# Bias-table product padded to all 128 partitions, and the GpSimd weight-split order in the attention step loop

A Trainium2 kernel in raw Bass, reviewed for correctness before it was run.

## The reference

~~~python
import jax, jax.numpy as jnp
from jax import lax
import numpy as np
D_MODEL = 1024
BATCH = 1
SEQ = 512
DEPTH = 1
HEAD_DIM = 64
MOBA_HEADS = 8
MOBA_BLOCK = 256
MOBA_TOPK = 3
SWA_Q_HEADS = 8
SWA_KV_HEADS = 2
SWA_WINDOW = 128
N_REL_BUCKETS = 32
REL_MAX_DISTANCE = 2048
D_FF = 4 * D_MODEL
Q_CHUNK = 128
NORM_EPS = 1e-6
MOBA_WIDTH = MOBA_HEADS * HEAD_DIM
SWA_Q_WIDTH = SWA_Q_HEADS * HEAD_DIM
SWA_KV_WIDTH = SWA_KV_HEADS * HEAD_DIM
N_ATTN_HEADS = MOBA_HEADS + SWA_Q_HEADS
IN_WIDTH = 3 * MOBA_WIDTH + SWA_Q_WIDTH + 2 * SWA_KV_WIDTH + 2 * D_MODEL
kernel_name = "hybrid_moba_swa_gated_block"
def rms_norm(x, g):
    xf = x.astype(jnp.float32)
    y = xf * lax.rsqrt(jnp.mean(xf * xf, axis=-1, keepdims=True) + NORM_EPS)
    return (y * g.astype(jnp.float32)).astype(x.dtype)
def rel_bucket(dist):
    n = jnp.maximum(dist, 0)
    exact = N_REL_BUCKETS // 2
    nf = jnp.maximum(n, 1).astype(jnp.float32)
    large = exact + (jnp.log(nf / exact) / np.float32(np.log(REL_MAX_DISTANCE / exact))
                     * (N_REL_BUCKETS - exact)).astype(jnp.int32)
    large = jnp.minimum(large, N_REL_BUCKETS - 1)
    return jnp.where(n < exact, n, large)
def moba_attention(q, k, v, bias_table):
    B, H, S, hd = q.shape
    nb = -(-S // MOBA_BLOCK)
    pad = nb * MOBA_BLOCK - S
    kp = jnp.pad(k, ((0, 0), (0, 0), (0, pad), (0, 0)))
    vp = jnp.pad(v, ((0, 0), (0, 0), (0, pad), (0, 0)))
    kb = kp.reshape(B, H, nb, MOBA_BLOCK, hd)
    vb = vp.reshape(B, H, nb, MOBA_BLOCK, hd)
    kmean = jnp.mean(kb.astype(jnp.float32), axis=3)
    gate = jnp.einsum('bhsd,bhnd->bhsn', q.astype(jnp.float32), kmean)
    qblk = jnp.arange(S) // MOBA_BLOCK
    past = jnp.arange(nb)[None, :] < qblk[:, None]
    gate = jnp.where(past[None, None], gate, -jnp.inf)
    n_sel = min(MOBA_TOPK, nb)
    _, sel = lax.top_k(gate, n_sel)
    sel_valid = sel < qblk[None, None, :, None]
    scale = HEAD_DIM ** -0.5
    n_chunks = S // Q_CHUNK
    q_c = q.reshape(B, H, n_chunks, Q_CHUNK, hd).transpose(2, 0, 1, 3, 4)
    sel_c = sel.reshape(B, H, n_chunks, Q_CHUNK, n_sel).transpose(2, 0, 1, 3, 4)
    val_c = sel_valid.reshape(B, H, n_chunks, Q_CHUNK, n_sel).transpose(2, 0, 1, 3, 4)
    b_ix = jnp.arange(B)[:, None, None, None]
    h_ix = jnp.arange(H)[None, :, None, None]
    h5 = jnp.arange(H)[None, :, None, None, None]
    offs = jnp.arange(MOBA_BLOCK)
    bias_t = bias_table.T.astype(jnp.float32)
    n_past = n_sel * MOBA_BLOCK
    def chunk(args):
        c, qc, sc, vc = args
        qpos = c * Q_CHUNK + jnp.arange(Q_CHUNK)
        kg = kb[b_ix, h_ix, sc]
        vg = vb[b_ix, h_ix, sc]
        lp = jnp.einsum('bhqd,bhqnkd->bhqnk', qc, kg).astype(jnp.float32) * scale
        kpos_p = sc[..., None] * MOBA_BLOCK + offs
        lp = lp + bias_t[h5, rel_bucket(qpos[None, None, :, None, None] - kpos_p)]
        lp = jnp.where(vc[..., None], lp, -jnp.inf)
        ob = (c * Q_CHUNK) // MOBA_BLOCK
        ko = lax.dynamic_index_in_dim(kb, ob, axis=2, keepdims=False)
        vo = lax.dynamic_index_in_dim(vb, ob, axis=2, keepdims=False)
        lo = jnp.einsum('bhqd,bhkd->bhqk', qc, ko).astype(jnp.float32) * scale
        d_o = qpos[:, None] - (ob * MOBA_BLOCK + offs)[None, :]
        lo = lo + bias_t[:, rel_bucket(d_o)][None]
        lo = jnp.where((d_o >= 0)[None, None], lo, -jnp.inf)
        logits = jnp.concatenate([lp.reshape(B, H, Q_CHUNK, n_past), lo], axis=-1)
        p = jax.nn.softmax(logits, axis=-1)
        out = (jnp.einsum('bhqk,bhqkd->bhqd', p[..., :n_past].astype(vg.dtype),
                          vg.reshape(B, H, Q_CHUNK, n_past, hd))
               + jnp.einsum('bhqk,bhkd->bhqd', p[..., n_past:].astype(vo.dtype), vo))
        return out.astype(q.dtype)
    outs = lax.map(chunk, (jnp.arange(n_chunks), q_c, sel_c, val_c))
    return outs.transpose(1, 2, 0, 3, 4).reshape(B, H, S, hd)
def swa_attention(q, k, v, sinks, bias_table):
    B, HQ, S, hd = q.shape
    HKV = k.shape[1]
    G = HQ // HKV
    W = SWA_WINDOW
    nb = S // W
    qb = q.reshape(B, HKV, G, nb, W, hd)
    kb = k.reshape(B, HKV, nb, W, hd)
    vb = v.reshape(B, HKV, nb, W, hd)
    zpad = ((0, 0), (0, 0), (1, 0), (0, 0), (0, 0))
    kband = jnp.concatenate([jnp.pad(kb, zpad)[:, :, :-1], kb], axis=3)
    vband = jnp.concatenate([jnp.pad(vb, zpad)[:, :, :-1], vb], axis=3)
    scale = HEAD_DIM ** -0.5
    logits = jnp.einsum('bkgnqd,bkncd->bkgnqc', qb, kband).astype(jnp.float32) * scale
    kj = jnp.arange(2 * W) - W
    dist = jnp.arange(W)[:, None] - kj[None, :]
    bias = bias_table.T.astype(jnp.float32)[:, rel_bucket(dist)].reshape(HKV, G, 1, W, 2 * W)
    in_win = (dist >= 0) & (dist < W)
    real = (jnp.arange(nb)[:, None] * W + kj[None, :]) >= 0
    mask = in_win[None] & real[:, None, :]
    logits = jnp.where(mask, logits + bias, -jnp.inf)
    sink = jnp.broadcast_to(sinks.astype(jnp.float32).reshape(1, HKV, G, 1, 1, 1),
                            logits.shape[:-1] + (1,))
    p = jax.nn.softmax(jnp.concatenate([logits, sink], axis=-1), axis=-1)[..., :-1]
    out = jnp.einsum('bkgnqc,bkncd->bkgnqd', p.astype(vband.dtype), vband)
    return out.reshape(B, HQ, S, hd).astype(q.dtype)
def _heads(t, n):
    B, S, _ = t.shape
    return t.reshape(B, S, n, HEAD_DIM).transpose(0, 2, 1, 3)
def _merge_heads(t):
    B, H, S, hd = t.shape
    return t.transpose(0, 2, 1, 3).reshape(B, S, H * hd)
def setup_inputs(seed: int = 0) -> dict:
    key = jax.random.key(seed)
    ks = jax.random.split(key, 20)
    f32 = jnp.float32
    nrm = lambda k, shape, s: jax.random.normal(k, shape, f32) * s
    return {
        "x": nrm(ks[0], (BATCH, SEQ, D_MODEL), 1.0),
        "rel_bias": nrm(ks[1], (N_REL_BUCKETS, N_ATTN_HEADS), 0.5),
        "g_mix": 1.0 + nrm(ks[2], (DEPTH, D_MODEL), 0.02),
        "w_in": nrm(ks[3], (DEPTH, D_MODEL, IN_WIDTH), D_MODEL ** -0.5),
        "b_gate": nrm(ks[4], (DEPTH, 2 * D_MODEL), 0.02),
        "q_norm_a": 1.0 + nrm(ks[5], (DEPTH, HEAD_DIM), 0.02),
        "k_norm_a": 1.0 + nrm(ks[6], (DEPTH, HEAD_DIM), 0.02),
        "q_norm_b": 1.0 + nrm(ks[7], (DEPTH, HEAD_DIM), 0.02),
        "k_norm_b": 1.0 + nrm(ks[8], (DEPTH, HEAD_DIM), 0.02),
        "sinks": nrm(ks[9], (DEPTH, SWA_Q_HEADS), 0.5),
        "w_branch_a": nrm(ks[10], (DEPTH, MOBA_WIDTH, D_MODEL), MOBA_WIDTH ** -0.5),
        "w_branch_b": nrm(ks[11], (DEPTH, SWA_Q_WIDTH, D_MODEL), SWA_Q_WIDTH ** -0.5),
        "w_out": nrm(ks[12], (DEPTH, D_MODEL, D_MODEL), D_MODEL ** -0.5),
        "g_ffn": 1.0 + nrm(ks[13], (DEPTH, D_MODEL), 0.02),
        "w_ff1": nrm(ks[14], (DEPTH, D_MODEL, D_FF), D_MODEL ** -0.5),
        "w_ff2": nrm(ks[15], (DEPTH, D_FF, D_MODEL), D_FF ** -0.5),
    }
def reference(x, rel_bias, g_mix, w_in, b_gate, q_norm_a, k_norm_a, q_norm_b, k_norm_b,
              sinks, w_branch_a, w_branch_b, w_out, g_ffn, w_ff1, w_ff2):
    bias_a = rel_bias[:, :MOBA_HEADS]
    bias_b = rel_bias[:, MOBA_HEADS:]
    splits = np.cumsum([MOBA_WIDTH, MOBA_WIDTH, MOBA_WIDTH, SWA_Q_WIDTH,
                        SWA_KV_WIDTH, SWA_KV_WIDTH, D_MODEL]).tolist()
    for l in range(DEPTH):
        h = rms_norm(x, g_mix[l])
        proj = h @ w_in[l]
        qa, ka, va, qb, kb, vb, ga, gb = jnp.split(proj, splits, axis=-1)
        qa = rms_norm(_heads(qa, MOBA_HEADS), q_norm_a[l])
        ka = rms_norm(_heads(ka, MOBA_HEADS), k_norm_a[l])
        va = _heads(va, MOBA_HEADS)
        qb = rms_norm(_heads(qb, SWA_Q_HEADS), q_norm_b[l])
        kb = rms_norm(_heads(kb, SWA_KV_HEADS), k_norm_b[l])
        vb = _heads(vb, SWA_KV_HEADS)
        ya = _merge_heads(moba_attention(qa, ka, va, bias_a))
        yb = _merge_heads(swa_attention(qb, kb, vb, sinks[l], bias_b))
        gate_a = jax.nn.sigmoid((ga + b_gate[l, :D_MODEL]).astype(jnp.float32)).astype(x.dtype)
        gate_b = jax.nn.sigmoid((gb + b_gate[l, D_MODEL:]).astype(jnp.float32)).astype(x.dtype)
        merged = gate_a * (ya @ w_branch_a[l]) + gate_b * (yb @ w_branch_b[l])
        x = x + merged @ w_out[l]
        h2 = rms_norm(x, g_ffn[l])
        x = x + jnp.square(jax.nn.relu(h2 @ w_ff1[l])) @ w_ff2[l]
    return x
_drawn_inputs = setup_inputs
def setup_inputs(seed=0):
    import zlib
    import numpy as np
    out = dict(_drawn_inputs(seed))
    spreads = {}
    factors = {'g_mix': 8.0,
     'b_gate': 8.0,
     'q_norm_a': 8.0,
     'k_norm_a': 8.0,
     'q_norm_b': 8.0,
     'k_norm_b': 8.0,
     'sinks': 29.841,
     'g_ffn': 8.669}
    for name, (base, spread) in spreads.items():
        noise = np.random.default_rng([zlib.crc32(name.encode()), seed]).standard_normal(out[name].shape)
        drawn = base * np.exp(spread * noise) if base else spread * noise
        out[name] = __import__('jax').numpy.asarray(drawn.astype(out[name].dtype))
    for name, factor in factors.items():
        out[name] = (out[name] * factor).astype(out[name].dtype)
    return out
~~~

## The kernel before

This version passed the check below.

Parts that the change does not touch are left out, as marked.

~~~python
import numpy as np
import concourse.bass as bass
from concourse import mybir
from contextlib import ExitStack
D, S, HD, DFF = 1024, 512, 64, 4096
P = 128
KT = D // P
QT = S // P
NBUCKET, MAXDIST, WINDOW = 32, 2048, 128
EPS = 1e-6
MASK = -1e30
NH = 16
N_QKV, N_GATE, N_BRANCH, N_OUT = 18, 16, 8, 8
G_GATE = N_QKV
G_BRANCH = G_GATE + N_GATE
G_OUT = G_BRANCH + N_BRANCH
G_FF = G_OUT + N_OUT
CHUNKS, TILES = 8, 4
N_FF = CHUNKS * TILES
G_DOWN = G_FF + N_FF
N_SLABS = G_DOWN + N_FF
LATE = G_BRANCH + 2
AHEAD = 7
RAW, WS = 4, 2
FIRST = 4
WARM_UP = 10
N_VA = 4
QKV_KIND = ["va"] * N_VA + ["k", "q", "q", "q", "q"] + ["k", "q"] * 4 + ["v"]
QKV_TILE = [None] * N_VA + [0, 1, 2, 3, 4] + [5, 9, 6, 10, 7, 11, 8, 12] + [0]
FIRST_A = 9
Y_B, Y_A = 1, 9
C_MIX, C_FFN, C_BGATE, C_NORM, C_SINK, N_PAR = 0, 8, 16, 32, 36, 44
T_A, T_B, N_TAB = 0, 640, 1024
B11, B12, B21, B22 = range(4)
PRODUCTS = 7
X_BANK, Z_BANK, Y_BANK = 0, 2, 4
BANK_OF = [X_BANK, Z_BANK, Y_BANK, X_BANK, Z_BANK, Y_BANK, Z_BANK]
READ_LAST = [3, 6, 5, 0, 1, 2, 4]
OPENS = (0, 1, 2)
SUM_OF = [None, 1, 3, 0, 3, 1, 2]
SLOT = [0, 1, 2, 3, 0, 1, 2]
FREED_BY = [4, 5, 6, 3, 0, 1, 2]
LAST_FREED_BY = [4, None, None, 3, 5, 6, 0]
U_ORDER = [0, 4, 1, 2, 3, 5, 6]
LAST_UNITS = [0, 3, 1, 2, 4, 5, 6]
LAST_HALF = 7
T_UNITS, B_UNITS = (1, 2, 4, 6), (0, 3, 5)
LAST_T_UNITS, LAST_B_UNITS = (1, 6), (0, 2, 3, 4, 5)
STEPS = 4 * NH // 2
def norm_column(slab):
    return C_NORM + (0 if slab < FIRST_A else 2) + (QKV_KIND[slab] == "q")
def build(nc, x_t, slabs, params, table, onehot, tab_dram, out):
    F32, R = mybir.dt.float32, mybir.dt.float32r
    ALU, ACT = mybir.AluOpType, mybir.ActivationFunctionType
    ctx = ExitStack()
    with ctx:
        def sb(name, shape, dt):
            return ctx.enter_context(nc.sbuf_tensor(name, shape, dt))
# ... lines 59 to 62 left out
        def sem(name):
            return ctx.enter_context(nc.semaphore(name))
# ... lines 65 to 68 left out
        qk_hi, qk_hi_again = two("qk_hi", [P, 13, S])
        qk_lo, qk_lo_again = two("qk_lo", [P, 13, S])
        v_parts = sb("v_parts", [P, 5, D], R)
        vb_parts = v_parts[:, 0, :].rearrange("p (r a d) -> p r a d", r=QT, a=4)
# ... lines 73 to 87 left out
        softmax = sb("softmax", [P, 3, 8], F32)
        neg, den, rec = (softmax[:, j, :] for j in range(3))
        r_col = softmax[:, 0, 0:QT]
        diagonal = store[:, 12, 0:P]
        bank = [ctx.enter_context(nc.psum_tensor(f"bank{i}", [P, 512], F32)) for i in range(8)]
        xsq = [store[:, j, :] for j in (8, 9, 10, 11)]
        x_sum = store[:, 12, :]
        x_sum_hi, x_sum_lo = pt_hi[:, 2, :], pt_hi[:, 3, :]
        mean_ones = pt_lo[:, 1, P:P + 1]
        r_inv_sq = store[:, 11, :]
        r_root, r_root_sq = store[:, 6, :], store[:, 10, :]
        sq, mean_sq = [store[:, j, :] for j in (14, 3)], [store[:, j, :] for j in (15, 0)]
        root, root_sq = [store[:, j, :] for j in (8, 1)], [store[:, j, :] for j in (7, 2)]
        fix = store[:, 9, :]
        pre = [store[:, 13, :], store[:, 5, :]]
        sq_hi, sq_lo = [pt_hi[:, j, :] for j in (0, 1)], [pt_lo[:, j, :] for j in (0, 2)]
        pre_v = store[:, 10, :]
        tab = bias_m[0:NH, 0:2, :].rearrange("p a n -> p (a n)")
        hot = probs[0:NBUCKET + 1, 0:2, :].rearrange("p a n -> p (a n)")
        tabw = probs[0:NBUCKET + 1, 2, 0:NH]
        hot_tile = [QKV_TILE[15], QKV_TILE[16]]
        hot_r = [qk_hi[0:NBUCKET + 1, t, :] for t in hot_tile]
        tabw_hi, tabw_lo = (qk_lo[0:NBUCKET + 1, QKV_TILE[16], NH * j:NH * (j + 1)] for j in range(2))
        tmp_a, tmp_b = probs[:, 0, :], probs[:, 1, :]
        def flat(block):
            return block.rearrange("p a n -> p (a n)")
        v_block = [v_parts[:, j, :] for j in range(5)]
        raw_b = [flat(bias_m[:, 0:2, :]), flat(bias_m[:, 2:4, :]),
                 flat(qk_hi_again[:, 8:10, :]), flat(qk_hi_again[:, 10:12, :])]
        t_1, t_2 = flat(qk_lo_again[:, 8:10, :]), flat(qk_lo_again[:, 10:12, :])
        unit_from = [raw_b[B11], t_2, t_1, raw_b[B21], raw_b[B12], raw_b[B22], t_2]
        unit_hi = v_block[0:4]
        unit_lo = [v_block[4], flat(pt_hi[:, 0:2, :]), flat(pt_hi[:, 2:4, :]), flat(pt_lo[:, 0:2, :])]
        slab_2, slab_3 = (G_FF + 2) % WS, (G_FF + 3) % WS
        last_from = unit_from[:6] + [raw_b[B11]]
        last_hi = [unit_hi[0], w_hi[:, slab_2, :], w_hi[:, slab_3, :], unit_hi[3], unit_hi[1], unit_hi[2], unit_hi[0]]
        last_lo = [unit_lo[0], w_lo[:, slab_2, :], w_lo[:, slab_3, :], unit_lo[3], unit_lo[1], unit_lo[2], unit_lo[0]]
        def w_slot(k, c):
            return last_hi[k] if isinstance(c, int) and c == CHUNKS - 1 and k in (1, 2) else None
        def unit_at(k, c):
            if isinstance(c, int) and c == CHUNKS - 1:
                return last_from[k], last_hi[k], last_lo[k]
            return unit_from[k], unit_hi[SLOT[k]], unit_lo[SLOT[k]]
        u_raw = probs
# ... lines 132 to 144 left out
        x_arrived = [sem(f"x_arrived{i}") for i in range(KT)]
        par_arrived = sem("par_arrived")
        tab_arrived = sem("tab_arrived")
        tab_stored = sem("tab_stored")
        bias_arrived = [sem(f"bias_arrived{i}") for i in range(4)]
        out_stored = sem("out_stored")
        const_ready, ident_ready = sem("const_ready"), sem("ident_ready")
        par_ready = sem("par_ready")
        w_hi_ready, w_lo_ready = sem("w_hi_ready"), sem("w_lo_ready")
        slab_done = sem("slab_done")
        acc_read = sem("acc_read")
        x_hi_ready, x_lo_ready = sem("x_hi_ready"), sem("x_lo_ready")
        xsq_ready, xsum_ready = sem("xsq_ready"), sem("xsum_ready")
        va_hi_ready, va_lo_ready = sem("va_hi_ready"), sem("va_lo_ready")
        r_col_ready = sem("r_col_ready")
        xsum_hi_ready, xsum_lo_ready = sem("xsum_hi_ready"), sem("xsum_lo_ready")
        first_arrived = [sem("first_arrived0"), sem("first_arrived1")]
        first_ready = sem("first_ready")
        rest_ready = sem("rest_ready")
        ms_done, ms_ready, r_root_ready, r_ready = (sem(n) for n in ("ms_done", "ms_ready", "r_root_ready", "r_ready"))
        tab_done, tab_copied = sem("tab_done"), sem("tab_copied")
        hot_ready, tabw_hi_ready, tabw_lo_ready = sem("hot_ready"), sem("tabw_hi_ready"), sem("tabw_lo_ready")
        pre_ready, pre_v_ready = sem("pre_ready"), sem("pre_v_ready")
        sq_ready, ss_done, ss_read = sem("sq_ready"), sem("ss_done"), sem("ss_read")
        sq_lo_ready = sem("sq_lo_ready")
        root_ready, fix_ready = sem("root_ready"), sem("fix_ready")
        qk_hi_ready, qk_lo_ready = sem("qk_hi_ready"), sem("qk_lo_ready")
        vt_done, v_hi_ready, v_lo_ready = sem("vt_done"), sem("v_hi_ready"), sem("v_lo_ready")
        scores_done, max_ready = sem("scores_done"), sem("max_ready")
        sink_ready, exp_ready = sem("sink_ready"), sem("exp_ready")
        rec_ready, probs_ready = sem("rec_ready"), sem("probs_ready")
        pt_done, pt_hi_ready, pt_lo_ready = sem("pt_done"), sem("pt_hi_ready"), sem("pt_lo_ready")
        pv_done, y_part_ready, y_sum_ready = sem("pv_done"), sem("y_part_ready"), sem("y_sum_ready")
        y_hi_ready, y_lo_ready = sem("y_hi_ready"), sem("y_lo_ready")
        gate_ready = sem("gate_ready")
        part_ready, m_ready = sem("part_ready"), sem("m_ready")
        m_hi_ready, m_lo_ready = sem("m_hi_ready"), sem("m_lo_ready")
        x2_arrived = [sem(f"x2_arrived{i}") for i in range(KT)]
        x1_hi_ready, x1_lo_ready = sem("x1_hi_ready"), sem("x1_lo_ready")
        x1t_done, x1_rows_ready = sem("x1t_done"), sem("x1_rows_ready")
        ms2_ready, r2_ready = sem("ms2_ready"), sem("r2_ready")
        relu_ready, u_ready, s_ready = sem("relu_ready"), sem("u_ready"), sem("s_ready")
        u_hi_ready, u_lo_ready = sem("u_hi_ready"), sem("u_lo_ready")
# ... lines 188 to 203 left out
        N_QK, N_V = qk_count(N_QKV), v_count(N_QKV)
        LAST_Q, LAST_V = N_QKV - 2, N_QKV - 1
# ... lines 206 to 212 left out
        HEADS = [slice(0, HD), slice(HD, P)]
# ... lines 214 to 225 left out
        SCORE_GROUPS = [(0, 1), (2, 3), (4, 5, 6), (7, 8, 9), (10, 11, 12), (13, 14, 15)]
# ... lines 227 to 278 left out
        HALVES = [slice(0, S // 2), slice(S // 2, S)]
# ... lines 280 to 288 left out
        def _(sp):
# ... lines 290 to 306 left out
            for k in range(KT):
# ... lines 308 to 310 left out
                sp.dma_start(store[:, k, :], x_t[k]).then_inc(x_arrived[k], 16)
            sp.dma_start(hot, onehot).then_inc(tab_arrived, 16)
            sp.dma_start(tabw[0:NBUCKET, :], table).then_inc(tab_arrived, 16)
            def load_down(b, src):
                sp.dma_start(raw_b[b], src).then_inc(b_arrived[b], 16)
# ... lines 316 to 320 left out
            for g in range(2, G_FF + AHEAD):
# ... lines 322 to 334 left out
                if G_OUT + 5 <= g < G_OUT + 9:
                    if g == G_OUT + 5:
                        sp.wait_ge(max_ready, 2 * STEPS)
                        sp.wait_ge(slab_done, G_OUT)
                    b = (B11, B12, B22, B21)[g - G_OUT - 5]
# ... lines 340 to 353 left out
                reload(B12, product_done, product_count(4, 1, c), c)
                reload(B22, b_lo_ready, c * 3 + 3, c)
                reload(B21, t_lo_ready, c * 4 + 4, c)
            with sp.Fori(0, CHUNKS - 2) as c:
                loads(c, range(AHEAD, AHEAD + TILES))
            loads(CHUNKS - 2, [AHEAD])
            def store_part(count, j, m, part):
                sp.wait_ge(out_ready, count)
                at = slice(S * (j % 2) + part.start, S * (j % 2) + part.stop)
                sp.dma_start(out[tokens(j, m)][:, at], sums[j][m][:, part]).then_inc(out_stored, 16)
            for n, (j, m) in enumerate([(j, m) for j in (0, 3, 1, 2) for m in range(2)][:-1]):
                store_part(n + 1, j, m, slice(0, S))
            for h, part in enumerate(HALVES):
                store_part(8 + h, 2, 1, part)
            sp.wait_ge(out_stored, 16 * 9)
        @block.gpsimd
        def _(pool):
            pool.memset(ident[:, :], 0.0).then_inc(ident_ready, 1)
            pool.wait_ge(ident_ready, 1)
            pool.affine_select(out=ident[:, :], in_=ident[:, :], compare_op=ALU.not_equal, fill=1.0,
                               base=0, pattern=[[-1, P]], channel_multiplier=1).then_inc(ident_ready, 1)
            pool.wait_ge(arrived[0], 16)
            pool.wait_ge(w_hi_ready, 1)
            pool.tensor_scalar(w_hi[:, 0, FIRST * P:D], w_raw[:, 0, FIRST * P:D], 1.0, 0.0,
                               ALU.mult, ALU.add).then_inc(w_hi_ready, 1)
            def split_lo(g, count):
                pool.wait_ge(w_hi_ready, count)
                pool.tensor_tensor(w_lo[:, g % WS, :], w_raw[:, g % RAW, :],
                                   w_hi[:, g % WS, :].bitcast(F32), ALU.subtract).then_inc(w_lo_ready, 1)
            def qk_split_lo(g):
                t, n = QKV_TILE[g], qk_count(g)
                pool.wait_ge(qk_hi_ready, n + 1)
                pool.tensor_tensor(qk_lo[:, t, :], pre[n % 2], qk_hi[:, t, :].bitcast(F32),
                                   ALU.subtract).then_inc(qk_lo_ready, 1)
            def normalise(step):
                for u, i, e, qt in units(step):
                    n = P * key_tiles(i, qt)[1]
                    pool.wait_ge(rec_ready, step + 1)
                    pool.tensor_scalar(probs[:, u % 4, 0:n], probs[:, u % 4, 0:n], rec[:, u % 8:u % 8 + 1], 1.0,
                                       ALU.mult, ALU.mult).then_inc(probs_ready, 1)
            def y_lo(p):
                pool.wait_ge(y_hi_ready, p + 1)
                pool.tensor_tensor(qk_lo[:, y_tile(p), :], y_both[:, :], qk_hi[:, y_tile(p), :].bitcast(F32),
                                   ALU.subtract).then_inc(y_lo_ready, 1)
            pool.wait_ge(w_lo_ready, 3)
            for s in range(4, G_GATE + 2):
                if s == 5:
                    pool.wait_ge(r_col_ready, 1)
                split_lo(s, s + 3)
                if s - 4 >= N_VA:
                    qk_split_lo(s - 4)
            for step in range(STEPS + 1):
                if step >= 1:
                    normalise(step - 1)
                if step == 4:
                    qk_split_lo(LAST_Q)
                if step >= 3 and step % 2:
                    s = G_GATE + 2 + (step - 3) // 2
                    split_lo(s, s + 3)
                if step >= 8 and step % 4 == 0:
                    y_lo(step // 4 - 2)
            split_lo(G_BRANCH + 1, G_BRANCH + 4)
            split_lo(LATE + 1, LATE + 4)
            for g in range(LATE + 2, G_FF + 3):
                split_lo(g, g + 3)
            def up_lo(j, c):
                split_lo(G_FF + j, c * TILES + (G_FF + j + 3))
            def down_lo(k, c):
                from_, high, low = unit_at(k, c)
                pool.wait_ge(unit_hi_ready, unit_count(k, c))
                pool.tensor_tensor(low, from_, high.bitcast(F32), ALU.subtract).then_inc(b_lo_ready, 1)
            def chunk_lows(c):
                down_lo(0, c)
                up_lo(3, c)
                up_lo(4, c)
                down_lo(3, c)
                up_lo(5, c)
                up_lo(6, c)
                down_lo(5, c)
            def last_lows(c):
                down_lo(0, c)
                up_lo(3, c)
                pool.wait_ge(s_ready, c * 4 + 4)
                down_lo(2, c)
                pool.wait_ge(u_lo_ready, u_count(2, c))
                down_lo(3, c)
                down_lo(4, c)
                pool.wait_ge(u_lo_ready, u_count(3, c))
                down_lo(5, c)
            with pool.Fori(0, CHUNKS - 1) as c:
                chunk_lows(c)
            last_lows(CHUNKS - 1)
        @block.scalar
        def _(act):
            def split_hi(g, c=0):
                act.wait_ge(arrived[g % RAW], 16 * (g // RAW + 1) + c * (16 * TILES // RAW))
                if g >= WS:
                    act.wait_ge(slab_done, c * TILES + (g - WS + 1))
                act.activation(w_hi[:, g % WS, :], w_raw[:, g % RAW, :], ACT.Copy).then_inc(w_hi_ready, 1)
            def hi_part(g, part, loaded):
                act.wait_ge(loaded, 16)
                act.activation(w_hi[:, g, part], w_raw[:, g, part], ACT.Copy).then_inc(w_hi_ready, 1)
            load_first(act, 0)
            act.preload_act_table_set("natural_log_exp_and_others")
# ... lines 458 to 487 left out
            def qkv_hi(g):
                n, t = qk_count(g), QKV_TILE[g]
                act.wait_ge(pre_ready, n + 1)
                if t in hot_tile:
                    act.wait_ge(tab_done, 2)
                act.activation(qk_hi[:, t, :], pre[n % 2], ACT.Copy).then_inc(qk_hi_ready, 1)
            def v_hi(g):
                act.wait_ge(vt_done, v_count(g) + 1)
                act.activation(vb_parts[:, :, 0::2, :],
                               bank[5][:, :].rearrange("p (t e d) -> p t e d", t=QT, e=2),
                               ACT.Copy).then_inc(v_hi_ready, 1)
            def qkv_root(g):
                n = qk_count(g)
                act.wait_ge(ss_read, n + 1)
                if n >= 2:
                    act.wait_ge(fix_ready, 2 * (n - 1))
                power(root[n % 2], root_sq[n % 2], mean_sq[n % 2], root_ready, 3 * n + 3)
            def va_hi(r):
                act.wait_ge(slab_done, N_VA)
                act.wait_ge(r_col_ready, r + 1)
                act.activation(va_hi_part[r], va_tile(r), ACT.Copy,
                               scale=r_col[:, r:r + 1]).then_inc(va_hi_ready, 1)
            split_hi(3)
            split_hi(4)
            act.wait_ge(ms_ready, 1)
            power(r_root, r_root_sq, r_inv_sq, r_root_ready, 3)
            split_hi(5)
            for r in range(QT):
                va_hi(r)
            def table_hi():
                act.wait_ge(tab_arrived, 32)
                act.wait_ge(const_ready, 3)
                act.activation(tabw_hi, tabw, ACT.Copy).then_inc(tabw_hi_ready, 1)
                for h in range(2):
                    act.activation(hot_r[h], hot[:, S * h:S * h + S], ACT.Copy).then_inc(hot_ready, 1)
            for g in range(N_VA, N_QKV):
                split_hi(g + 2)
                if g == 7:
                    table_hi()
                if not is_v(g):
                    qkv_square(g)
                if g - 2 >= N_VA:
                    qkv_hi(g - 2)
                if N_VA <= g - 1 < LAST_Q:
                    qkv_root(g - 1)
            def exps(step):
                for u, i, e, qt in units(step):
                    n = P * key_tiles(i, qt)[1]
                    if i < 8:
                        if u >= 4:
                            act.wait_ge(pt_done, u - 3)
                        act.activation(probs[:, u % 4, n:n + 1], par[:, C_SINK + i:C_SINK + i + 1],
                                       ACT.Copy).then_inc(sink_ready, 1)
                        act.wait_ge(sink_ready, u + 1)
                        n += 1
                    act.wait_ge(max_ready, u + 1)
# ... lines 544 to 546 left out
            def probs_t_hi(step):
                for u, i, e, qt in units(step):
                    keys = key_columns(i, qt)
                    act.wait_ge(pt_done, u + 1)
                    act.activation(pt_hi[:, slot(u), keys], bank[5 + e][:, keys], ACT.Copy).then_inc(pt_hi_ready, 1)
            def gate(n):
                for j in (n, 8 + n):
                    act.wait_ge(acc_read, read(G_GATE + j))
                    act.activation(store[:, j, :], store[:, j, :], ACT.Sigmoid,
                                   bias=par[:, C_BGATE + j:C_BGATE + j + 1]).then_inc(gate_ready, 1)
            def y_parts(p):
                for i in (2 * p, 2 * p + 1):
                    act.wait_ge(pv_done, i + 1)
                    if p:
                        act.wait_ge(y_sum_ready, i - 1)
                    act.activation(y_part(i), y_bank(i % 2)[HD:P, :], ACT.Copy).then_inc(y_part_ready, 1)
            def y_hi(p):
                act.wait_ge(y_sum_ready, 2 * p + 2)
                act.activation(qk_hi[:, y_tile(p), :], y_both[:, :], ACT.Copy).then_inc(y_hi_ready, 1)
            act.wait_ge(par_ready, 3)
            for step in range(STEPS + 2):
# ... lines 568 to 588 left out
            for n in range(N_BRANCH):
# ... lines 590 to 592 left out
                act.wait_ge(m_ready, n + 1)
                act.activation(x_hi[:, n, :], tmp_a, ACT.Copy).then_inc(m_hi_ready, 1)
            def x1_rows_copy(n):
                act.wait_ge(x1t_done, n + 1)
                act.activation(x1_rows[:, :, P * n:P * n + P], bank[n % 5][:, :].rearrange("p (t n) -> p t n", t=QT),
                               ACT.Copy).then_inc(x1_rows_ready, 1)
            for n in range(N_OUT):
                split_hi(G_OUT + n + 2)
# ... lines 601 to 612 left out
            def down_hi(k, c):
# ... lines 614 to 620 left out
                else:
                    act.wait_ge(product_done, freed_count(k, c))
                act.activation(high, from_, ACT.Copy).then_inc(unit_hi_ready, 1)
            def u_part_hi(k, c):
                if k in (1, 2, 4, 5):
                    act.wait_ge(s_ready, c * 4 + {4: 1, 2: 2, 1: 3, 5: 4}[k])
                else:
                    act.wait_ge(u_ready, c * TILES + (3 if k == 0 else 4))
                act.activation(halves(x_hi[:, k, :]), u_from[k], ACT.Copy).then_inc(u_hi_ready, 1)
            def mean_squares(t):
                act.activation(flat(store[:, 2 * t:2 * t + 2, :]), x1_rows[:, t, :], ACT.Square,
# ... lines 632 to 694 left out
        def _(dve):
# ... lines 696 to 701 left out
            last.then_inc(const_ready, 1)
            dve.memset(tabw[NBUCKET:NBUCKET + 1, :], MASK).then_inc(const_ready, 1)
            dve.wait_ge(par_arrived, 16)
            for a in (1, 3):
                col = par[:, C_NORM + a:C_NORM + a + 1]
                dve.tensor_scalar(col, col, HD ** -0.5, None, ALU.mult).then_inc(par_ready, 1)
            sinks = par[:, C_SINK:C_SINK + 8]
            dve.tensor_scalar(sinks, sinks, -1.0, None, ALU.mult).then_inc(par_ready, 1)
            def split_first(g):
                part = slice(0, FIRST * P)
                dve.wait_ge(w_hi_ready, 2 * g + 1)
                dve.tensor_tensor(w_lo[:, g, part], w_raw[:, g, part], w_hi[:, g, part].bitcast(F32),
                                  ALU.subtract).then_inc(first_ready, 1)
            def split_rest(g):
                part = slice(FIRST * P, D)
                dve.wait_ge(w_hi_ready, 2 * g + 2)
                dve.tensor_tensor(w_lo[:, g, part], w_raw[:, g, part], w_hi[:, g, part].bitcast(F32),
                                  ALU.subtract).then_inc(rest_ready, 1)
            for k in range(KT):
                if k == 0:
# ... lines 722 to 728 left out
                dve.scalar_tensor_tensor(out=x_lo[:, k, :], in0=store[:, k, :],
                                         scalar=par[:, C_MIX + k:C_MIX + k + 1],
                                         in1=x_hi[:, k, :].bitcast(F32), op0=ALU.mult,
                                         op1=ALU.subtract).then_inc(x_lo_ready, 1)
            def split_lo(g, lots):
                dve.wait_ge(w_hi_ready, g + 3)
                dve.tensor_tensor(w_lo[:, g % WS, :], w_raw[:, g % RAW, :],
                                  w_hi[:, g % WS, :].bitcast(F32), ALU.subtract).then_inc(w_lo_ready, lots)
            split_lo(2, 2)
            for k in range(1, KT):
# ... lines 739 to 747 left out
            dve.wait_ge(xsum_ready, KT - 1)
            dve.tensor_tensor(x_sum_lo, x_sum, x_sum_hi.bitcast(F32), ALU.subtract).then_inc(xsum_lo_ready, 1)
            def refine(out_, root_, square, x, ready, count):
                dve.scalar_tensor_tensor(out=out_, in0=square, scalar=-0.5, in1=x, op0=ALU.mult,
# ... lines 752 to 755 left out
            def qk_split_squares(g):
# ... lines 757 to 760 left out
                dve.tensor_tensor(sq_lo[n % 2], sq[n % 2], sq_hi[n % 2].bitcast(F32),
                                  ALU.subtract).then_inc(sq_lo_ready, 1)
            def x_mean_square():
                dve.wait_ge(ms_done, 1)
                dve.tensor_scalar(r_inv_sq, bank[5][:, :], EPS, None, ALU.add).then_inc(ms_ready, 1)
                dve.wait_ge(r_root_ready, 3)
                refine(r_all[:, :], r_root, r_root_sq, r_inv_sq, r_ready, 2)
# ... lines 768 to 776 left out
            def va_lo(r):
                dve.wait_ge(va_hi_ready, r + 1)
                dve.scalar_tensor_tensor(out=va_lo_part[r], in0=va_tile(r), scalar=r_col[:, r:r + 1],
                                         in1=va_hi_part[r].bitcast(F32), op0=ALU.mult,
                                         op1=ALU.subtract).then_inc(va_lo_ready, 1)
            def qk_mean(g):
                n = qk_count(g)
# ... lines 784 to 809 left out
            def v_split_lo(g):
                t = QKV_TILE[g]
                dve.wait_ge(v_hi_ready, v_count(g) + 1)
                dve.tensor_tensor(vb_parts[:, :, 1::2, :],
                                  bank[5][:, :].rearrange("p (t e d) -> p t e d", t=QT, e=2),
                                  vb_parts[:, :, 0::2, :].bitcast(F32),
                                  ALU.subtract).then_inc(v_lo_ready, 1)
            def table_half(h):
                dve.wait_ge(tab_done, h + 1)
                dve.tensor_copy(tab[:, S * h:S * h + S], bank[5][0:NH, :]).then_inc(tab_copied, 1)
            x_mean_square()
            r_column(0)
            va_lo(0)
            for r in range(1, QT):
                r_column(r)
            for r in range(1, QT):
                va_lo(r)
            for g in range(N_VA, N_QKV):
                if g in (10, 11):
                    table_half(g - 10)
                if g == 8:
                    dve.wait_ge(tabw_hi_ready, 1)
                    dve.tensor_tensor(tabw_lo, tabw, tabw_hi.bitcast(F32), ALU.subtract).then_inc(tabw_lo_ready, 1)
                if not is_v(g):
                    qk_split_squares(g)
                else:
                    v_scale(g)
                if N_VA <= g - 1 < LAST_Q:
                    qk_norm(g - 1)
                if not is_v(g):
                    qk_mean(g)
            def scores_max(u, i, e, qt):
                n = P * key_tiles(i, qt)[1]
                step = u // 2
                dve.wait_ge(scores_done, 2 * (score_group(step)[-1] + 1))
                if qt == QT - 1:
                    dve.wait_ge(bias_arrived[i % 4], 16 * (i // 4 + 1))
                if u >= 4:
                    dve.wait_ge(pt_done, u - 3)
                dve.tensor_tensor_reduce(
                    out=probs[:, u % 4, 0:n], in0=scores_at(step, e), in1=bias_m[:, i % 4, bias_columns(i, n)],
                    scale=-1.0, scalar=par[:, C_SINK + i:C_SINK + i + 1] if i < 8 else 3e38,
                    op0=ALU.add, op1=ALU.min, accum_out=neg[:, u % 8:u % 8 + 1]).then_inc(max_ready, 1)
            def reciprocals(step):
# ... lines 854 to 856 left out
            def probs_t_lo(u, i, e, qt):
                keys = key_columns(i, qt)
                dve.wait_ge(pt_hi_ready, u + 1)
                dve.tensor_tensor(pt_lo[:, slot(u), keys], bank[5 + e][:, keys], pt_hi[:, slot(u), keys].bitcast(F32),
                                  ALU.subtract).then_inc(pt_lo_ready, 1)
            def gate_scale(j):
                dve.wait_ge(slab_done, G_GATE + j + 1)
                dve.tensor_tensor(store[:, j, :], gate_bank(j)[:, :], r_all[:, :],
                                  ALU.mult).then_inc(acc_read, 1)
# ... lines 866 to 872 left out
            def y_lo(p):
                dve.wait_ge(y_hi_ready, p + 1)
                dve.tensor_tensor(qk_lo[:, y_tile(p), :], y_both[:, :], qk_hi[:, y_tile(p), :].bitcast(F32),
                                  ALU.subtract).then_inc(y_lo_ready, 1)
            dve.wait_ge(par_ready, 3)
            for step in range(STEPS + 2):
# ... lines 879 to 895 left out
            for n in range(N_BRANCH):
# ... lines 897 to 905 left out
                if g + 2 == LATE:
                    dve.wait_ge(w_hi_ready, LATE + 3)
                    dve.wait_ge(w_lo_ready, LATE - 1)
                    dve.tensor_tensor(w_lo[:, LATE % WS, :], w_raw[:, LATE % RAW, :],
                                      w_hi[:, LATE % WS, :].bitcast(F32), ALU.subtract).then_inc(w_lo_ready, 1)
                dve.wait_ge(part_ready, n + 1)
                dve.wait_ge(acc_read, read(g))
                dve.tensor_tensor(tmp_a, tmp_a, tmp_b, ALU.add).then_inc(m_ready, 1)
                dve.wait_ge(m_hi_ready, n + 1)
                dve.tensor_tensor(x_lo[:, n, :], tmp_a, x_hi[:, n, :].bitcast(F32),
                                  ALU.subtract).then_inc(m_lo_ready, 1)
            for n in range(N_OUT):
                g = G_OUT + n
# ... lines 919 to 923 left out
                dve.scalar_tensor_tensor(out=qk_lo[:, n, :], in0=store[:, n, :],
                                         scalar=par[:, C_FFN + n:C_FFN + n + 1],
                                         in1=qk_hi[:, n, :].bitcast(F32), op0=ALU.mult,
                                         op1=ALU.subtract).then_inc(x1_lo_ready, 1)
            def weight_sum_1(c):
                dve.wait_ge(b_arrived[B11], c * 16 + 16)
                dve.wait_ge(b_arrived[B12], c * 16 + 16)
                dve.tensor_tensor(t_1, raw_b[B12], raw_b[B11], ALU.subtract).then_inc(t_ready, 1)
            def weight_sum_2(c):
                dve.wait_ge(b_arrived[B22], c * 16 + 16)
                dve.wait_ge(t_ready, c * 4 + 1)
                dve.tensor_tensor(t_2, raw_b[B22], t_1, ALU.subtract).then_inc(t_ready, 1)
            def weight_sum_3(c):
                dve.tensor_tensor(raw_b[B12], raw_b[B22], raw_b[B12], ALU.subtract).then_inc(t_ready, 1)
            def weight_sum_4(c):
                dve.wait_ge(b_arrived[B21], c * 16 + 16)
                dve.tensor_tensor(t_2, raw_b[B21], t_2, ALU.subtract).then_inc(t_ready, 1)
            def weight_sums(c):
                weight_sum_1(c)
# ... lines 943 to 947 left out
            def down_lo(k, c):
                from_, high, low = unit_at(k, c)
                dve.wait_ge(unit_hi_ready, unit_count(k, c))
                dve.tensor_tensor(low, from_, high.bitcast(F32), ALU.subtract).then_inc(t_lo_ready, 1)
            def u_part_lo(k, c):
                dve.wait_ge(u_hi_ready, u_count(k, c))
                dve.tensor_tensor(halves(x_lo[:, k, :]), u_from[k], halves(x_hi[:, k, :]).bitcast(F32),
                                  ALU.subtract).then_inc(u_lo_ready, 1)
            def u_sums_even(c):
                dve.wait_ge(u_ready, c * TILES + 3)
                dve.tensor_tensor(s_3, a11, a21, ALU.subtract).then_inc(s_ready, 1)
                u_part_lo(0, c)
                u_part_lo(4, c)
            def u_sums_odd(c):
                dve.wait_ge(u_ready, c * TILES + 4)
                dve.tensor_tensor(a21, a21, a22, ALU.add).then_inc(s_ready, 1)
                dve.wait_ge(s_ready, c * 4 + 2)
                dve.tensor_tensor(s_2, a21, a11, ALU.subtract).then_inc(s_ready, 1)
                dve.wait_ge(s_ready, c * 4 + 3)
                dve.tensor_tensor(s_4, a12, s_2, ALU.subtract).then_inc(s_ready, 1)
            def u_sums(c):
                u_sums_odd(c)
# ... lines 970 to 1023 left out
            dve.wait_ge(b_lo_ready, c * 3 + 1)
            dve.tensor_tensor(last_from[6], raw_b[B21], t_2, ALU.subtract).then_inc(t_ready, 1)
            u_sums_odd(c)
            dve.wait_ge(rest_sum_ready, 6)
# ... lines 1028 to 1072 left out
        def _(pe):
# ... lines 1074 to 1118 left out
            def table_product(h):
                if h:
                    pe.wait_ge(tab_copied, 1)
                else:
                    pe.wait_ge(hot_ready, 2)
                    pe.wait_ge(tabw_lo_ready, 1)
                    pe.wait_ge(ms_ready, 1)
                pe.matmul(bank[5][0:NH, :], tabw_hi, hot_r[h], start=True, stop=False)
                pe.matmul(bank[5][0:NH, :], tabw_lo, hot_r[h], start=False, stop=True).then_inc(tab_done, 1)
            def mean_square(out_):
                mean = mean_ones.to_broadcast([P, P])
# ... lines 1130 to 1172 left out
            AFTER = {(g, KT - 1): g - 1 for g in range(N_VA + 2, LAST_V)}
# ... lines 1174 to 1203 left out
            def probs_transpose(step):
                for u, i, e, qt in units(step):
# ... lines 1206 to 1208 left out
                    elif u == 1:
                        pe.wait_ge(acc_read, read(G_GATE))
                    k0, nk = key_tiles(i, qt)
                    for j in range(nk):
# ... lines 1213 to 1269 left out
            def branch_b(n, kts=(0, 1, 2, 3)):
                g = G_BRANCH + n
                if kts[0] == 0:
# ... lines 1273 to 1275 left out
                    elif n == 1:
                        pe.wait_ge(max_ready, 2 * STEPS)
                    else:
                        pe.wait_ge(acc_read, read(g - 2))
# ... lines 1280 to 1289 left out
            values(STEPS - 1)
            pe.wait_ge(max_ready, 2 * STEPS)
            pe.wait_ge(y_lo_ready, NH // 2 - 1)
            branch_a(0, [4, 5, 6])
            branch_b(1)
            pe.wait_ge(y_lo_ready, NH // 2)
            branch_a(0, [7])
            pe.wait_ge(acc_read, read(G_BRANCH - 1))
# ... lines 1298 to 1346 left out
            def product(k, c, final=False):
# ... lines 1348 to 1356 left out
                for m in range(2):
# ... lines 1358 to 1366 left out
                    else:
                        product_part(k, m, out_, high, low, slice(0, S), k in OPENS).then_inc(product_done, 1)
            pe.wait_ge(w_lo_ready, G_FF)
            for kt in range(KT):
# ... lines 1371 to 1407 left out
def kernel(**inputs):
# ... lines 1409 to 1429 left out
    def twice(v):
        return np.tile(v.reshape(-1, 1), (2, 1))
    params = np.concatenate(
        [columns(a["g_mix"]), columns(a["g_ffn"]), columns(a["b_gate"]), twice(a["k_norm_b"]),
         twice(a["q_norm_b"]), twice(a["k_norm_a"]), twice(a["q_norm_a"]),
         np.tile(a["sinks"].reshape(1, 8)[:, order_b], (P, 1))], axis=1)
# ... lines 1436 to 1443 left out
    aps = [nc.dram_tensor(k, v.shape, F32, kind="ExternalInput").ap() for k, v in arrays.items()]
    tab_dram = nc.dram_tensor("tab_dram", (NH, N_TAB), F32, kind="Internal").ap()
    out = nc.dram_tensor("out", (QT, P, D), F32, kind="ExternalOutput").ap()
# ... lines 1447 to 1450 left out
~~~

## The change

The bias-table product used to contract over 33 partitions (32 buckets plus the mask row). It now contracts over all 128: GpSimd zeroes the two one-hot tiles and the 32 table columns at the start, and the real 33 rows are written over the zeros afterwards. Separately, at one attention step GpSimd computes the low part of the next gate weight slab before it normalises the previous step's probabilities, to use time it would spend waiting for the reciprocals.

~~~diff
--- before.py
+++ after.py
@@ -105,10 +105,11 @@
         tab = bias_m[0:NH, 0:2, :].rearrange("p a n -> p (a n)")
         hot = probs[0:NBUCKET + 1, 0:2, :].rearrange("p a n -> p (a n)")
         tabw = probs[0:NBUCKET + 1, 2, 0:NH]
         hot_tile = [QKV_TILE[15], QKV_TILE[16]]
-        hot_r = [qk_hi[0:NBUCKET + 1, t, :] for t in hot_tile]
-        tabw_hi, tabw_lo = (qk_lo[0:NBUCKET + 1, QKV_TILE[16], NH * j:NH * (j + 1)] for j in range(2))
+        known = slice(0, NBUCKET + 1)
+        hot_r = [qk_hi[:, t, :] for t in hot_tile]
+        tabw_hi, tabw_lo = (qk_lo[:, QKV_TILE[16], NH * j:NH * (j + 1)] for j in range(2))
         tmp_a, tmp_b = probs[:, 0, :], probs[:, 1, :]
         def flat(block):
             return block.rearrange("p a n -> p (a n)")
         v_block = [v_parts[:, j, :] for j in range(5)]
@@ -162,8 +163,9 @@
         first_ready = sem("first_ready")
         rest_ready = sem("rest_ready")
         ms_done, ms_ready, r_root_ready, r_ready = (sem(n) for n in ("ms_done", "ms_ready", "r_root_ready", "r_ready"))
         tab_done, tab_copied = sem("tab_done"), sem("tab_copied")
+        pad_ready = sem("pad_ready")
         hot_ready, tabw_hi_ready, tabw_lo_ready = sem("hot_ready"), sem("tabw_hi_ready"), sem("tabw_lo_ready")
         pre_ready, pre_v_ready = sem("pre_ready"), sem("pre_v_ready")
         sq_ready, ss_done, ss_read = sem("sq_ready"), sem("ss_done"), sem("ss_read")
         sq_lo_ready = sem("sq_lo_ready")
@@ -371,8 +373,11 @@
             pool.memset(ident[:, :], 0.0).then_inc(ident_ready, 1)
             pool.wait_ge(ident_ready, 1)
             pool.affine_select(out=ident[:, :], in_=ident[:, :], compare_op=ALU.not_equal, fill=1.0,
                                base=0, pattern=[[-1, P]], channel_multiplier=1).then_inc(ident_ready, 1)
+            for t in hot_tile:
+                pool.memset(qk_hi_again[:, t, :], 0.0).then_inc(pad_ready, 1)
+            pool.memset(qk_lo_again[:, QKV_TILE[16], 0:2 * NH], 0.0).then_inc(pad_ready, 1)
             pool.wait_ge(arrived[0], 16)
             pool.wait_ge(w_hi_ready, 1)
             pool.tensor_scalar(w_hi[:, 0, FIRST * P:D], w_raw[:, 0, FIRST * P:D], 1.0, 0.0,
                                ALU.mult, ALU.add).then_inc(w_hi_ready, 1)
@@ -402,15 +407,17 @@
                 split_lo(s, s + 3)
                 if s - 4 >= N_VA:
                     qk_split_lo(s - 4)
             for step in range(STEPS + 1):
+                weights = G_GATE + 2 + (step - 3) // 2 if step >= 3 and step % 2 else None
+                if step == STEPS // 2 - 3:
+                    split_lo(weights, weights + 3)
                 if step >= 1:
                     normalise(step - 1)
                 if step == 4:
                     qk_split_lo(LAST_Q)
-                if step >= 3 and step % 2:
-                    s = G_GATE + 2 + (step - 3) // 2
-                    split_lo(s, s + 3)
+                if weights and step != STEPS // 2 - 3:
+                    split_lo(weights, weights + 3)
                 if step >= 8 and step % 4 == 0:
                     y_lo(step // 4 - 2)
             split_lo(G_BRANCH + 1, G_BRANCH + 4)
             split_lo(LATE + 1, LATE + 4)
@@ -516,11 +523,12 @@
                 va_hi(r)
             def table_hi():
                 act.wait_ge(tab_arrived, 32)
                 act.wait_ge(const_ready, 3)
-                act.activation(tabw_hi, tabw, ACT.Copy).then_inc(tabw_hi_ready, 1)
+                act.wait_ge(pad_ready, 3)
+                act.activation(tabw_hi[known, :], tabw, ACT.Copy).then_inc(tabw_hi_ready, 1)
                 for h in range(2):
-                    act.activation(hot_r[h], hot[:, S * h:S * h + S], ACT.Copy).then_inc(hot_ready, 1)
+                    act.activation(hot_r[h][known, :], hot[:, S * h:S * h + S], ACT.Copy).then_inc(hot_ready, 1)
             for g in range(N_VA, N_QKV):
                 split_hi(g + 2)
                 if g == 7:
                     table_hi()
@@ -828,9 +836,10 @@
                 if g in (10, 11):
                     table_half(g - 10)
                 if g == 8:
                     dve.wait_ge(tabw_hi_ready, 1)
-                    dve.tensor_tensor(tabw_lo, tabw, tabw_hi.bitcast(F32), ALU.subtract).then_inc(tabw_lo_ready, 1)
+                    dve.tensor_tensor(tabw_lo[known, :], tabw, tabw_hi[known, :].bitcast(F32),
+                                      ALU.subtract).then_inc(tabw_lo_ready, 1)
                 if not is_v(g):
                     qk_split_squares(g)
                 else:
                     v_scale(g)
~~~

## The check

The check is the build for the chip, then a run in the instruction-level simulator with its race detector on. The run must end, and the outputs must be finite and agree with the reference within bounds. The ways it can end:

A. it passes
B. a data race: two accesses to the same memory (SBUF, PSUM or DRAM) that nothing orders, a PSUM bank conflict among them
C. a semaphore race: a wait that different increments can meet, or an increment or clear that is not ordered with a wait and can change what the wait sees
D. deadlock or hang: instructions wait on each other for ever, whether the build finds the cycle, the simulator stops, or the run times out
E. NaN or inf turns up in an output or on the way
F. wrong values: finite, but they differ from the reference by more than the check allows
G. a read of memory that was never written or still holds another tile's data, or an access out of bounds
H. the build refuses the kernel: no space, an operand or instruction that the hardware rules do not allow, or a check of the builder such as low-precision accumulation
I. the chip stops the program with an error

## The review, before the run

**Padding: writers, readers, order.** `hot_tile` is `[QKV_TILE[15], QKV_TILE[16]]` = [8, 12]. GpSimd zeroes `qk_hi_again[:, t, :]` for both tiles and `qk_lo_again[:, 12, 0:2 * NH]`. That covers `tabw_hi` (columns 0–15) and `tabw_lo` (16–31) on all partitions.

- ScalarE writes the known rows after `act.wait_ge(pad_ready, 3)`. `pad_ready` has exactly three increments, all from GpSimd and outside any loop, so 3 means all are complete.
- VectorE writes `tabw_lo[known, :]` after `tabw_hi_ready`, which comes after that wait.
- The PE waits for `hot_ready` 2 and `tabw_lo_ready` 1. Both follow the memsets through ScalarE, so rows 33–127 are ordered before the matmul reads them.
- Reuse is ordered. `qkv_hi` waits for `tab_done` 2 before rewriting tile 8 or 12. GpSimd's `qk_split_lo` into `qk_lo` tile 12 waits for `qk_hi_ready`, which follows. Its overwrite of its own memset is therefore ordered through ScalarE, not only by program order.
- No early use of tiles 8 or 12 is visible before `table_hi`. Constants, squares and sums live in `store`, `pt_hi` and `pt_lo`; the raw down-weights arrive much later. Hidden early code remains a small risk.

**Alias and dtype.** `qk_hi` is float32r; `qk_hi_again` serves as plain fp32 (`raw_b`). Separate allocations would add 52 KiB per partition to an already large working set, so they must share an address. Zero is exact in either format. Writing through the alias and reading through the float32r name is new in the visible code, and a producer check on rounded operands could object. The alias is a separate tensor that already takes unrounded fp32 writes, so refusal is unlikely.

**Shapes and numerics.** Stationary [128, 16], moving [128, 512], output `bank[5][0:NH, :]`. Both operands are zero in the padded rows, so they add 0·0 and no NaN. Slices `[known, :]` match the 33-row `tabw` and `hot`.

**Reordered split.** `STEPS` is 32, so the special step is 13 and `weights` = 18 + 2 + 5 = 25. The later branch is skipped only there, so every slab is still split once and in the same order. The `w_lo_ready` and `probs_ready` counts are unchanged. `split_lo(25, 28)` still needs `w_hi_ready` 28, and `split_hi(25)` needs `slab_done` 24, so `w_lo[:, 1, :]` is free.

**Least trusted place: a cycle at step 13.** GpSimd now waits for `split_hi(25)` before `normalise(12)`. It would hang if ScalarE ran `probs_t_hi(12)` before `split_hi(25)`, or the PE ran the step-12 transposes before slab 23 finished.

- Slab 18 is read before the first transpose into bank 6 (`elif u == 1: pe.wait_ge(acc_read, read(G_GATE))`). Sixteen gate slabs over 32 steps put slab 23 near PE steps 10–11, while `probs_transpose(12)` belongs near step 13.
- `exps(13)` and `scores_max(13)` have u = 26 and 27, so they wait for `pt_done` 23 and 24. Those are step-11 transposes and do not need `normalise(12)`.
- Step 14 needs `pt_done` 25, which does need `normalise(12)`. Nothing visible makes slab 25 depend on step 14.
- The exact place of `split_hi(25)` in ScalarE's loop is not shown, so this is not fully closed. Step 13 opens the score group `(13, 14, 15)`, where late reciprocals would leave GpSimd idle. That fits a move made because the high part is ready first.

**Other checks.** `weights` is either None or at least 20, so the truth test is sound. `y_lo` runs at steps divisible by four and is untouched. One more semaphore fits. PSUM bank use and its guards do not change.

Chances: A 79%, B 4%, C 1%, D 10%, E 1%, F 1%, G 1%, H 3%, I 0%.

Forecast: A

## The result

The version read memory that it had not written, or went out of bounds.

~~~text
RuntimeError: Attempt to read data for sbuf tensor qk_lo (id: 15) accessed memory that's potentially conflicting with
  - qk_lo_again_52 (line 62, 
~~~

## The repair

A later version passed the same check. Against the failing version:

~~~diff
--- before.py
+++ after.py
@@ -369,20 +369,20 @@
                 store_part(8 + h, 2, 1, part)
             sp.wait_ge(out_stored, 16 * 9)
         @block.gpsimd
         def _(pool):
             pool.memset(ident[:, :], 0.0).then_inc(ident_ready, 1)
             pool.wait_ge(ident_ready, 1)
             pool.affine_select(out=ident[:, :], in_=ident[:, :], compare_op=ALU.not_equal, fill=1.0,
                                base=0, pattern=[[-1, P]], channel_multiplier=1).then_inc(ident_ready, 1)
             for t in hot_tile:
-                pool.memset(qk_hi_again[:, t, :], 0.0).then_inc(pad_ready, 1)
-            pool.memset(qk_lo_again[:, QKV_TILE[16], 0:2 * NH], 0.0).then_inc(pad_ready, 1)
+                pool.memset(qk_hi[:, t, :].bitcast(F32), 0.0).then_inc(pad_ready, 1)
+            pool.memset(qk_lo[:, QKV_TILE[16], 0:2 * NH].bitcast(F32), 0.0).then_inc(pad_ready, 1)
             pool.wait_ge(arrived[0], 16)
             pool.wait_ge(w_hi_ready, 1)
             pool.tensor_scalar(w_hi[:, 0, FIRST * P:D], w_raw[:, 0, FIRST * P:D], 1.0, 0.0,
                                ALU.mult, ALU.add).then_inc(w_hi_ready, 1)
             def split_lo(g, count):
                 pool.wait_ge(w_hi_ready, count)
                 pool.tensor_tensor(w_lo[:, g % WS, :], w_raw[:, g % RAW, :],
                                    w_hi[:, g % WS, :].bitcast(F32), ALU.subtract).then_inc(w_lo_ready, 1)
             def qk_split_lo(g):
~~~

## Why

**What the lines do.** The change widens the operands of the table product from 33 rows to 128: `tabw_hi, tabw_lo = (qk_lo[:, QKV_TILE[16], ...` and `hot_r = [qk_hi[:, t, :] for t in hot_tile]`. The added rows are filled by GpSimd under other names: `pool.memset(qk_hi_again[:, t, :], 0.0)` and `pool.memset(qk_lo_again[:, QKV_TILE[16], 0:2 * NH], 0.0)`. `qk_lo` and `qk_lo_again` come from one call, `two("qk_lo", [P, 13, S])`. The tool's message treats them as overlapping tensors.

**The fault.** The simulator keeps, for each stretch of memory, which tensor wrote it last. It refuses a matmul's read through one tensor of bytes that still belong to another. The sequence in tile 12 of `qk_lo` is this:

- GpSimd's memset gives columns 0–31 on all 128 partitions to `qk_lo_again`.
- After `act.wait_ge(pad_ready, 3)`, ScalarE writes `tabw_hi[known, :]`. VectorE then writes `tabw_lo[known, :]`. `known` is `slice(0, NBUCKET + 1)`, so only 33 partitions go back to `qk_lo`.
- The other 128 − 33 = 95 partitions still belong to `qk_lo_again`.
- The PE runs `pe.matmul(bank[5][0:NH, :], tabw_hi, hot_r[h], start=True, stop=False)`, which reads all 128 partitions through `qk_lo`.

That matches the message: a read for `qk_lo` that conflicts with `qk_lo_again_52`. The bytes were written, and the semaphores order the writes before the read. What is wrong is the tensor name under which they were written.

That the alias did not trip before fits the lines shown: each read there takes bytes last written under the name it reads. `t_1` and `t_2` are views of `qk_lo_again`, and VectorE writes and reads them as such. The old product read from `qk_lo` only the 33 rows that had been written under that name.

**The repair.** It changes the destinations of the three memsets and nothing else. `pool.memset(qk_lo[:, QKV_TILE[16], 0:2 * NH].bitcast(F32), 0.0)` puts the zeros under the name that the matmul reads, so no byte of the operand belongs to the alias. This line removes the reported conflict. The `qk_hi` line, run for both tiles, removes the same pattern from the moving operand: `hot_r[h]` also spans 128 partitions, of which only 33 are rewritten. By the same reasoning that read would also have been refused, but no run with only the `qk_lo` line repaired is shown.

`.bitcast(F32)` keeps the fp32 view that the alias appears to have supplied. Whether a memset straight to the float32r tensor would build is not shown.

For the simulator this is a cure: the data really is written by the tensor that is read. If the two names start at the same address, the bytes and their order do not change, so on the machine it alters nothing.

The reordered `split_lo` at step 13, the `pad_ready` waits and the `known` slices all stay in the version that passed. None of them had to change.

**Not settled.** The message is cut off and names no instruction. The table product is inferred as the reader, because the other `qk_lo` read of that stretch in the changed lines, VectorE's `tabw_hi[known, :].bitcast(F32)`, covers only rows that ScalarE had just rewritten. This assumes tracking fine enough to tell partitions apart. The body of `two` is among the lines left out.

## On a chip

Probably only the checker objects: if `two` places both names at one address, the memset leaves true zeros where the matmul reads, and `pad_ready` orders them before that read. This rests on the code and on the overlap that the tool's message reports. The equal start address is not shown, and no chip run is shown.

## The review in hindsight

The review came to the right spot and closed it for the wrong reason. It wrote: "Writing through the alias and reading through the float32r name is new in the visible code, and a producer check on rounded operands could object. The alias is a separate tensor that already takes unrounded fp32 writes, so refusal is unlikely." It weighed only a dtype refusal at build (H) and never asked which tensor the simulator would count as owner of the bytes.

The earlier alias writes were taken as support, but they are also read through the alias: `t_1` is written and read as a view of `qk_lo_again`. They say nothing about a read that crosses names.

The bullet that says rows 33–127 "are ordered before the matmul reads them" is true but answers a race, not ownership. A count of rows written under `qk_lo` (33) against rows read under it (128) would have shown the gap, and G got 1%.

The worry over step 13 was unfounded: that reordering is still in the version that passed. The counts for `pad_ready` and the shapes were right.

## What to carry to other kernels

Where two tensors share memory, check for each read that every byte of it was last written under the same tensor name, partition by partition. Right order and right values are not enough for a simulator that tracks ownership. When a change widens an operand, list who wrote the added rows and through which name. If only another dtype is wanted, a `.bitcast` view of the tensor that will be read keeps the ownership, as the passing version shows.
